# A change to a kernel

A Trainium2 kernel in raw Bass. Each change is traced through the code before it is run; then its result is given, and at the end why.

## The inputs

From the reference program:

~~~python
D_MODEL = 2048
BATCH = 1
SEQ = 128
DEPTH = 2
DEC_BATCH = 1
DEC_SEQ = 128
PAST_LEN = 128
GRID_W = 64
HEAD_DIM = 128
N_Q_HEADS = D_MODEL // HEAD_DIM
N_KV_HEADS = 4
Q_PER_KV = N_Q_HEADS // N_KV_HEADS
ATTN_WIDTH = N_Q_HEADS * HEAD_DIM
KV_WIDTH = N_KV_HEADS * HEAD_DIM
WINDOW = 128
BLOCK = 128
ROPE_BASE = 10000.0
SSD_WIDTH = 2 * D_MODEL
SSD_HEADDIM = 64
N_SSD_HEADS = SSD_WIDTH // SSD_HEADDIM
D_STATE = 128
N_SSD_GROUPS = 8
HEADS_PER_GROUP = N_SSD_HEADS // N_SSD_GROUPS
SSD_CHUNK = 128
D_CONV = 5
BC_WIDTH = N_SSD_GROUPS * D_STATE
CONV_WIDTH = SSD_WIDTH + 2 * BC_WIDTH
EPS = 1e-6
IN_SPLITS = (ATTN_WIDTH, KV_WIDTH, KV_WIDTH, ATTN_WIDTH, CONV_WIDTH, SSD_WIDTH, N_SSD_HEADS, N_SSD_HEADS, D_MODEL, D_MODEL)
IN_WIDTH = 19584
kernel_name = 'bidir_ssd_swa_hybrid_dit_step'
~~~

The reference program's inputs, by name, type and shape:

~~~text
x_prompt: float32 [1, 128, 2048]
x_sample: float32 [1, 128, 2048]
c: float32 [1, 2048]
cache_k: float32 [1, 2, 128, 4, 128]
cache_v: float32 [1, 2, 128, 4, 128]
state_ssm_fwd: float32 [1, 2, 64, 64, 128]
state_ssm_bwd: float32 [1, 2, 64, 64, 128]
c_ctx: float32 [2048]
norm_g: float32 [2, 2048]
w_mod: float32 [2, 2048, 6144]
b_mod: float32 [2, 6144]
w_in: float32 [2, 2048, 19584]
conv_w: float32 [2, 5, 6144]
conv_b: float32 [2, 6144]
attn_sink: float32 [2, 16]
a_log_fwd: float32 [2, 64]
a_log_bwd: float32 [2, 64]
dt_bias_fwd: float32 [2, 64]
dt_bias_bwd: float32 [2, 64]
d_skip: float32 [2, 64]
ssd_norm_g: float32 [2, 4096]
w_pa: float32 [2, 2048, 2048]
w_ps: float32 [2, 4096, 2048]
w_out: float32 [2, 2048, 2048]
final_norm_g: float32 [2048]
~~~

## The kernel

This version passes the check below. Parts that the changes do not touch are left out, as marked.

~~~python
from contextlib import ExitStack
import concourse.bass as bass
from concourse import mybir
F32 = mybir.dt.float32
F32R = mybir.dt.float32r
ACT = mybir.ActivationFunctionType
ALU = mybir.AluOpType
AX_X = mybir.AxisListType.X
P = 128
D_MODEL = 2048
DEPTH = 2
TOK = 128
# ... lines 13 to 17 left out
HP = 64
NH = SSD_WIDTH // HP
NG = 8
HG = NH // NG
D_STATE = 128
BC_WIDTH = NG * D_STATE
# ... lines 24 to 27 left out
KT = D_MODEL // P
# ... lines 29 to 36 left out
PH_BC = PH_DT + 1
PH_SSD = PH_BC + 4
PH_PS = PH_SSD + 2 * NG
# ... lines 40 to 43 left out
CHUNKS = PH_OUT + 4
U_BC = 0
U_SSD = U_BC + 2
U_PS = U_SSD + NG
# ... lines 48 to 51 left out
USES = U_OUT + 2
PHASES = 9
NQ = 17
K_ID, K_U, K_L, K_COS, K_SIN, K_MOD, K_SEL, K_WIDTH = 0, 128, 256, 384, 512, 640, 648, 712
# ... lines 56 to 59 left out
MOD_CHUNKS = tuple((layer, col) for layer in range(DEPTH) for col in range(6))
# ... lines 61 to 64 left out
    L, lc = divmod(c, CHUNKS)
# ... lines 66 to 70 left out
def raw_tiles():
    after, m = {}, GROUP_TILES
    for layer in range(DEPTH):
        base = 8 * layer * CHUNKS
# ... lines 75 to 103 left out
def raw_order():
    of_half, of_tile, n = [], {}, 0
    for half in range(8 * DEPTH * CHUNKS):
# ... lines 107 to 113 left out
HOLDS = dict([(n, ("half", i)) for i, n in enumerate(LOAD_OF_HALF)] + [(n, ("tile", i)) for i, n in LOAD_OF_TILE.items()])
def constants():
    import numpy as np
    k = np.zeros((P, K_WIDTH), np.float32)
    t = np.arange(P)
    k[:, K_ID:K_ID + P] = np.eye(P)
# ... lines 120 to 122 left out
    freqs = (np.float32(10000.0) ** (-np.arange(half, dtype=np.float32) / np.float32(half))).astype(np.float32)
    for sec, pos in enumerate((t // 64, t % 64)):
        ang = pos.astype(np.float32)[:, None] * freqs[None, :]
        for hf, sign in enumerate((-1.0, 1.0)):
            at = sec * 64 + hf * 32
            k[:, K_COS + at:K_COS + at + 32] = np.cos(ang)
            k[:, K_SIN + at:K_SIN + at + 32] = sign * np.sin(ang)
# ... lines 130 to 143 left out
    def wait(self, n=None):
        self.eng.wait_ge(self.sem, self.n if n is None else n)
    def reset(self):
        if self.n:
            self.eng.wait_ge(self.sem, self.n)
            self.eng.sem_clear(self.sem)
            self.n = 0
def layout(inputs):
    import numpy as np
    def halves(w):
        depth, rows, cols = w.shape
        return w.reshape(depth, rows // 256, 2, P, cols // N, N).transpose(0, 4, 1, 3, 2, 5).reshape(depth, cols // N, rows // 256, P, 2 * N)
    given = {k: np.asarray(v) for k, v in inputs.items()}
    w_in, w_mod = given["w_in"], given["w_mod"]
    given["w_in"] = halves(np.concatenate([w_in[:, :, :C_DT], w_in[:, :, C_GA:]], axis=2))
    given["w_dt"] = w_in[:, :, C_DT:C_GA].reshape(DEPTH, 1, D_MODEL // 256, 2, P, 2 * NH).transpose(0, 1, 2, 4, 3, 5)\
        .reshape(DEPTH, 1, D_MODEL // 256, P, 4 * NH)
    for name in ("w_ps", "w_pa", "w_out"):
        given[name] = halves(given[name])
# ... lines 163 to 168 stand in the diff
    with ExitStack() as ctx:
        def sb(name, shape, dt=F32):
            return ctx.enter_context(nc.sbuf_tensor(name, shape, dt))
        def sem(name):
            return ctx.enter_context(nc.semaphore(name))
        x_dram = nc.dram_tensor("x_scratch", (2, TOK, D_MODEL), F32).ap()
        gate_dram = nc.dram_tensor("gate_scratch", (2, D_MODEL), F32).ap()
        hT_h = sb("hT_h", [P, KT, 256], F32R)
        hT_l = sb("hT_l", [P, KT, 256], F32R)
        with nc.sbuf_tensor("Zt", [P, Z_SLOTS, MOD_N], F32) as place:
            Zt = place
        Z = sb("Z", [P, 2, 32, 256], F32R)
        yT_h, yT_l = Z[:, 0], Z[:, 1]
        aT_h, aT_l = Z[:, 0, 0:16], Z[:, 0, 16:32]
        mT_h, mT_l = Z[:, 1, 0:16], Z[:, 1, 16:32]
        raw = sb("raw", [P, SLOTS, 2 * N])
        w_h = sb("w_h", [P, 4, 2, N], F32R)
        w_l = sb("w_l", [P, 4, 2, N], F32R)
        X = sb("X", [P, 4096])
        x2 = X[:].rearrange("p (s n) -> p s n", s=2)
        xc = X[:, 0:1024]
        xt = X[:, 1024:2048].rearrange("p (s n) -> p s n", s=2)
        y = X[:, 2048:3072].rearrange("p (s n) -> p s n", s=2)
        zs = X[:, 3072:4096].rearrange("p (s n) -> p s n", s=2)
        arena = sb("arena", [P, 9472])
        used_to = [0]
        def part(n, at=None):
            at = used_to[0] if at is None else at
            used_to[0] = at + n
            assert used_to[0] <= 9472
            return arena[:, at:at + n]
        BCX = part(4352, 0).rearrange("p (t n) -> p t n", n=256)
        BC = BCX[:, 1:17]
        E = [part(512).rearrange("p (d s n) -> p d s n", d=2, s=2) for _ in range(2)]
        xw = part(1024).rearrange("p (d n) -> p d n", d=2)
# ... lines 204 to 211 stand in the diff
            return BCX[:, q:q + 2, :].rearrange("p d (s n) -> p d s n", s=2)
        def Bt(q):
            return BC[:, NG + q, 0:P]
        h32 = [part(1024, 1024 * i) for i in range(4)]
        sq_dump = part(512, 512)
        rows = part(512, 4096).rearrange("p (t n) -> p t n", t=4)
        arow, dtb = [part(2 * NH) for _ in range(2)]
        xT = part(4096, 5376)
        xn = part(4096, 5376).rearrange("p (s n) -> p s n", s=2)
        dtz, dte, dtu, dtd, dtv, dtT = [part(256, 5376 + 256 * i) for i in range(6)]
        kT = part(1536, 0).rearrange("p (g b n) -> p g b n", g=4, b=3)
        vA = part(1536).rearrange("p (b n) -> p b n", b=3)
        qt = part(1024).rearrange("p (s n) -> p s n", s=2)
        qT = part(1024).rearrange("p (s h n) -> p s h n", s=2, h=4)
        Pc = part(512).rearrange("p (h n) -> p h n", h=4)
        Pl = part(1024).rearrange("p (h n) -> p h n", h=4)
        kraw = Pc.rearrange("p h n -> p (h n)")
        PT = part(1536).rearrange("p (b n) -> p b n", b=3)
        rtmp = PT[:, 0]
        zaT = part(1024)
        sg = part(1024, 8448).rearrange("p (s n) -> p s n", s=2)
        m32 = part(1024, 0).rearrange("p (s n) -> p s n", s=2)
        gb = [part(1024, 1024 + 1024 * i).rearrange("p (s n) -> p s n", s=2) for i in range(2)]
        xch = [part(1024, 3072 + 1024 * i).rearrange("p (s n) -> p s n", s=2) for i in range(2)]
        fng = part(2048, 5376)
        sel32 = part(NH, 4864)
        modg = part(512, 0).rearrange("p (t n) -> p t n", t=2)
        gbias = part(512).rearrange("p (t n) -> p t n", t=2)
        cst = sb("cst", [P, K_SEL])
        ident, Umat, Lmat = cst[:, K_ID:K_ID + P], cst[:, K_U:K_U + P], cst[:, K_L:K_L + P]
        one = cst[0:P, K_U + P - 1:K_U + P]
        sel = sb("sel", [P, NH], F32R)
        cond = sb("cond", [P, KT, 32])
        modcol = sb("modcol", [P, DEPTH, 3, KT])
# ... lines 246 to 256 left out
        PM = ctx.enter_context(nc.psum_tensor("PM", [P, 4, 512], F32))
        A = ctx.enter_context(nc.psum_tensor("A", [P, 4, 512], F32))
# ... lines 259 to 267 left out
        act_chain, dve_chain, pool_chain = sem("act_chain"), sem("dve_chain"), sem("pool_chain")
        S = {}
        def s_(name):
            if name not in S:
                S[name] = sem(name)
            return S[name]
        me = [None]
        DMA = 16
# ... lines 276 to 289 left out
        def hi_half(act, c, i, n=N):
# ... lines 291 to 294 left out
            act.activation(w_h[:, k % RING, :, 0:n], half_raw(k, n), ACT.Copy).then_inc(hi_ready, 1)
# ... lines 296 to 300 left out
        def mm_half(pe, c, i, kind, banks, hi, lo, last=7):
# ... lines 302 to 309 left out
            for kk in range(2):
                kt, wh = 2 * i + kk, w_h[:, k % RING, kk, :]
                if kind == "tok":
# ... lines 313 to 322 left out
            for kk in range(2):
                kt, wl = 2 * i + kk, w_l[:, k % RING, kk, :]
                if kind == "tok":
# ... lines 326 to 351 left out
        def mod_evac(act, q):
            act.wait_ge(mod_used, KT * (q + 1))
            act.wait_ge(s_("modsb_read"), q)
            act.activation(modsb[:], A[:, 3, 0:256], ACT.Copy).then_inc(s_("mod_evac"), 1)
        def cols_out(q):
            return A[:, 0, 0:16] if q == 0 else A[:, 3, 256:272] if q < 4 else A[:, 2, 0:16]
        def mod_cols(pe, q):
            pe.wait_ge(s_("mod_evac"), q + 1)
            pe.wait_ge(s_("modsb_read"), q)
            for c in range(2):
                mm = pe.matmul(cols_out(q)[:, c * 8:(c + 1) * 8], modsb[:, c * P:(c + 1) * P], cst[:, K_MOD:K_MOD + 8],
# ... lines 363 to 387 left out
        def wait_alone(eng, semaphore, value):
            eng.wait_ge(semaphore, value)
            eng.sem_inc(wait_passed, 1)
# ... lines 391 to 396 left out
        def span(start, n):
            return slice(start, start + n) if isinstance(start, int) else bass.ds(start, n)
# ... lines 399 to 409 left out
        def _(sp):
            at = [0]
            def load(src):
# ... lines 413 to 415 left out
                sp.dma_start(raw[:, n % SLOTS, 0:src.shape[-1]], src).then_inc(raw_loaded[n % SLOTS], DMA)
# ... lines 417 to 437 left out
            sp.dma_start(cst[:], a["cst"][:, 0:K_SEL]).then_inc(s_("const_loaded"), DMA)
            for m in range(KT):
                tile_to_z(m)
            for L in range(DEPTH):
                base = L * CHUNKS
                for g in range(4):
                    for i in (2 * g, 2 * g + 1):
                        half(L, base + PH_DT, i, a["w_dt"], 0)
# ... lines 446 to 449 left out
                for g in range(NG):
                    chunk(L, base + PH_SSD + g * 2, a["w_in"], B_XBC + g)
                    chunk(L, base + PH_SSD + g * 2 + 1, a["w_in"], B_ZS + g)
# ... lines 453 to 475 left out
        def _(pe):
# ... lines 477 to 480 left out
            def halves(c, kind, par, use, hi, lo, steps, first=0, n_halves=8):
                bank_wait(pe, par, use)
                for i in range(n_halves):
                    mm_half(pe, c, i, kind, pair(par), hi, lo, last=n_halves - 1)
                    tiles_behind(K(c, i))
                    for step in steps.get(first + i, ()):
                        step()
            def transpose(out, in_):
                return pe.transpose(out, in_, ident[0:in_.shape[0], 0:in_.shape[0]])
# ... lines 490 to 498 left out
            def layer(L, more):
                base, ub = L * CHUNKS, L * USES
# ... lines 501 to 509 left out
                def x_T(q):
# ... lines 511 to 519 left out
                    src = xn if L else x2
                    for t in range(4):
                        for s in range(2):
                            mm = transpose(x_banks(q)[:, t // 2, (t % 2) * 256 + s * P:(t % 2) * 256 + (s + 1) * P],
                                           src[:, s, (4 * q + t) * P:(4 * q + t + 1) * P])
# ... lines 525 to 548 left out
                for at in range(8 * FIRST):
# ... lines 550 to 558 left out
                    if at == 2:
                        bank_wait(pe, 1, ub + U_BC)
                    if at == 4:
                        bank_wait(pe, 0, ub + U_BC)
                    mm_half(pe, c, i, "ch" if lc else "dt", bc_banks(lc - 1) if lc else A[:, 0:1, :], hT_h, hT_l)
# ... lines 564 to 585 left out
                    fp32(A[:, 3, 0:256].rearrange("p (d s n) -> p d s n", d=2, s=2)[:, 1], Lmat, SA[:, 10:12, :], False)
                    fp32(A[:, 3, 256:384].rearrange("p (d n) -> p d n", d=2), one.to_broadcast([P, P]),
                         SA[:, 8:12:2, :], False).then_inc(s_("acs_ready"), 1)
                    for ds in range(4):
                        for w in range(2):
                            mm = fp32(A[NH * w:NH * w + NH, 0, ds * P:(ds + 1) * P], SA[:, 8 + ds, :], (Umat, Lmat)[ds // 2], ds == 0)
                    mm.then_inc(s_("acsT_done"), 1)
                halves(base + PH_BC + 3, "ch", 1, ub + U_BC + 1, hT_h, hT_l, {3: [log_decays]})
                end_phase(pe)
                def cb(q):
                    if q == 0:
                        pe.wait_ge(s_("conv_silu"), L * 12 + 3)
                        pe.wait_ge(s_("H_ready"), L + 1)
                        pe.wait_ge(s_("tail_ready"), L + 1)
                    if q == 4:
                        pe.wait_ge(s_("conv_silu"), L * 12 + 4)
                    if q >= 4:
                        pe.wait_ge(s_(("cb_even", "cb_odd")[q % 2]), L * 4 + (q - 4) // 2 + 1)
# ... lines 604 to 624 stand in the diff
                    mm = pe.matmul(b, sel[:, q * HG + h:q * HG + h + 1].to_broadcast([P, P]), H[:].rearrange("p d s n -> p (d s n)"),
# ... lines 626 to 632 stand in the diff
                        mm = fp32(A[:, d, :], BC[:, NG + q, P:256], ST[:, d, :], True)
                    mm.then_inc(s_("yoff_done"), 1)
                def xt_T(q):
                    pe.wait_ge(s_("xc_ready"), L * NG + q + 1)
                    pe.wait_ge(bank_free[1], ub + U_SSD + q + 2)
                    for s in range(2):
                        for t in range(4):
                            mm = transpose(PM[:, 2 + s, t * P:(t + 1) * P], xc[:, t * 256 + s * P:t * 256 + (s + 1) * P])
                    mm.then_inc(s_("xt_T"), 1)
                def y_diag(q, h):
                    if h == 0:
                        pe.wait_ge(s_("yoff_read"), L * NG + q + 1)
                        pe.wait_ge(s_("xt_ready"), L * NG + q + 1)
                    pe.wait_ge(s_("M_ready"), (L * NG + q) * HG + h + 1)
                    for s in range(2):
                        mm = fp32(A[:, s, h * HP:(h + 1) * HP], E[h % 4][:, 0, s, :], xt[:, s, h * HP:(h + 1) * HP], h == 0)
                    mm.then_inc(s_("y_part"), 1)
                def y_T(q):
# ... lines 651 to 660 left out
                def final_states(q):
                    pe.wait_ge(s_("exp_done"), (L * NG + q) * HG + HG)
                    pe.wait_ge(s_("xw_ready"), L * NG + q + 1)
                    for d in range(2):
                        for t in range(4):
                            mm = fp32(A[:, 2 + d, t * P:(t + 1) * P], xw[:, d, t * P:(t + 1) * P], Bt(q), t == 0)
                    mm.then_inc(s_("stf_done"), 1)
                def banks_back(q):
                    pe.wait_ge(s_("xt_ready"), L * NG + q + 1)
                    if q:
                        pe.wait_ge(s_("yT_read"), L * NG + q)
                def ssd_steps(q):
                    st = {0: [], 1: [lambda: y_start(q)], 2: [lambda: xt_T(q)], 11: [lambda: final_states(q)]}
                    if q:
                        st[4] = [lambda: y_T(q - 1)]
                    for h in range(HG):
                        st[h] = [lambda h=h: decay(q, h)] + st.get(h, [])
                        st[4 + h] = st.get(4 + h, []) + [lambda h=h: y_diag(q, h)]
# ... lines 679 to 688 stand in the diff
                end_phase(pe)
                def y_ready(n):
                    pe.wait_ge(s_("yT_read"), L * NG + n + ONE)
                def ps_body(j, steps):
                    halves(base + PH_PS + j * 3, "tok", 0, ub + U_PS + j, hT_h, hT_l, steps)
                    halves(base + PH_PS + j * 3 + 1, "tok", 1, ub + U_PS + j, yT_h, yT_l, steps, first=8, n_halves=16)
                st = ssd_steps(NG - 1)
                st[18] = [lambda: y_T(NG - 1)]
                st[21] = [lambda: y_ready(NG)]
                ps_body(0, st)
                for j in range(1, 4):
                    ps_body(j, {})
                end_phase(pe)
                def k_T():
                    if L == 0:
                        pe.wait_ge(s_("modsb_read"), 7)
                    pe.wait_ge(s_("k_ready"), L + 1)
                    pe.wait_ge(s_("kv_loaded"), (L + 1) * 2 * DMA)
                    for b, src in enumerate((kraw, qt[:, 1], qt[:, 0])):
                        for h in range(N_KV):
                            mm = transpose(A[:, b, h * P:(h + 1) * P], src[:, h * P:(h + 1) * P])
                    mm.then_inc(s_("k_T"), 1)
                halves(base + PH_KV, "tok", 0, ub + U_KV, hT_h, hT_l, {5: [lambda: mod_cols(pe, 6)]} if L == 0 else {})
                halves(base + PH_KV + 1, "tok", 1, ub + U_KV, hT_h, hT_l, {7: [k_T]})
# ... lines 713 to 722 left out
                def scores(g):
# ... lines 724 to 726 left out
                    kTg = kT[:, span(g, 1), :, :].rearrange("p g b n -> p (g b n)")
# ... lines 728 to 747 left out
                def q_body(g, steps):
                    st = dict(steps)
                    st[13] = [lambda: q_scores(g)]
                    halves(base + PH_Q + g * 2, "tok", 0, ub + U_Q + g, hT_h, hT_l, st)
                    halves(base + PH_Q + g * 2 + 1, "ch", 1, ub + U_Q + g, hT_h, hT_l, st, first=8)
# ... lines 753 to 767 left out
                def pa_body(j, steps):
                    c = base + PH_PA + j * 2
                    halves(c, "tok", 0, ub + U_PA + j, hT_h, hT_l, steps)
                    halves(c + 1, "tok", 1, ub + U_PA + j, aT_h, aT_l, steps, first=8)
# ... lines 772 to 784 left out
                for j in range(4):
# ... lines 786 to 792 left out
                    halves(base + PH_OUT + j, "tok", j % 2, ub + U_OUT + j // 2, mT_h, mT_l, st)
                end_phase(pe)
            for layer_index in range(0, DEPTH - 1):
                layer(layer_index, True)
            layer(DEPTH - 1, False)
        @block.scalar
        def _(act):
# ... lines 800 to 802 left out
            def halves(c, steps, first=0, n_halves=8, n=N):
                for i in range(n_halves):
                    hi_half(act, c, i, n)
                    for step in steps.get(first + i, ()):
                        step()
            for s, v in enumerate((a["c_ctx"], a["c"][0])):
# ... lines 809 to 814 left out
            act.activation(modcol[:].rearrange("p l w k -> p (l w k)"), A[:, 1, 0:96], F.Copy).then_inc(s_("modcol_ready"), 1)
# ... lines 816 to 831 left out
            def layer(L, more):
                base = L * CHUNKS
                def params():
                    act.wait_ge(s_("rows_T"), L + 1)
                    act.activation(chw[:], A[:, 3, 0:320], F.Copy).then_inc(s_("chw_ready"), 1)
                    act.wait_ge(s_("small_loaded"), (L + 1) * 5 * DMA)
                    act.activation(arow, arow, F.Exp).then_inc(s_("arow_exp"), 1)
                def h_hi(q):
                    act.wait_ge(s_("h32_ready"), L * 4 + q + 1)
                    act.activation(hT_h[:, 4 * q:4 * q + 4].rearrange("p k n -> p (k n)"), h32[q], F.Copy)\
                        .then_inc(s_("hT_hi"), 1)
                def xT_copy(q):
                    act.wait_ge(s_("xn_T"), q + 1)
                    act.activation(xT[:, q * 1024:(q + 1) * 1024], x_banks(q).rearrange("p b n -> p (b n)"), F.Copy)\
                        .then_inc(s_("xT_copied"), 1)
                def dt_copy():
                    chunk_done(act, base + PH_DT)
                    act.activation(dtT, A[:, 0, 0:256], F.Copy).then_inc(s_("dt_copied"), 1)
# ... lines 850 to 870 left out
                def H_hi():
                    act.wait_ge(s_("acsT_done"), L + 1)
                    act.activation(H[:].rearrange("p d s n -> p (d s n)"), A[:, 0, :], F.Copy).then_inc(s_("H_hi"), 1)
# ... lines 874 to 880 left out
                if L == 0:
# ... lines 882 to 889 left out
                    act.activation(sel[:], sel32, F.Copy).then_inc(s_("const_cast"), 1)
                    h_hi(0)
                    for g in range(3):
                        st[8 * g + 6] = [lambda g=g: mod_evac(act, g + 1)]
                        st[8 * g + 7] = [lambda g=g: h_hi(g + 1)]
                else:
                    st[3] = [lambda: squares_x(3, L * 4), lambda: h_hi(0)]
                    st[4] = [lambda: h_hi(1)]
                    st[5] = [lambda: h_hi(2), lambda: mod_evac(act, 10)]
                    st[6] = [lambda: h_hi(3)]
                for at in range(8 * FIRST):
                    g, (lc, ii) = at // 8, divmod(at % 8, 2)
                    hi_half(act, base + lc, 2 * g + ii, N if lc else 2 * NH)
                    for step in st.get(at, ()):
                        step()
                end_phase(act)
                end_phase(act)
                halves(base + PH_BC + 3, st, first=32)
                def cb_odd(q):
# ... lines 909 to 917 stand in the diff
                        act.wait_ge(s_("yz_ready"), L * NG + q)
                    act.activation(zs[:], PM[:, 2:4, :], F.Silu).then_inc(bank_free[1], 1)
                def xt_evac(q):
                    act.wait_ge(s_("xt_T"), L * NG + q + 1)
                    if q:
                        act.wait_ge(s_("yD_ready"), L * NG + q)
                    act.activation(xt[:], PM[:, 2:4, :], F.Copy).then_inc(s_("xt_ready"), 1)
                def exp(q, h):
                    G = L * NG + q
                    act.wait_ge(s_("decay_done"), G * HG + h + 1)
                    if h >= 4:
                        act.wait_ge(s_("y_part"), G * HG + h - 3)
                    e = E[h % 4]
                    for d in range(2):
                        for s in range(2):
                            ins = act.activation(e[:, d, s, :], A[:, 2 + h % 2, (2 * d + s) * P:(2 * d + s + 1) * P],
                                                 F.Relu, scale=-1.0, bias=SA[:, 2 * d + s, q * HG + h:q * HG + h + 1])
                    ch.link(ins)
                    ch.wait()
                    act.activation(e, e, F.Exp, scale=-1.0).then_inc(s_("exp_done"), 1)
                def y_hi(q):
                    act.wait_ge(s_("yT_done"), L * NG + q + 1)
                    src = A[:, 0:2, :] if q == NG - 1 else PM[:, 2:4, :]
                    for t in range(4):
                        mm = act.activation(yT_h[:, q * 4 + t, :], src[:, t // 2, (t % 2) * 256:(t % 2 + 1) * 256], F.Copy,
                                            scale=chw[:, 288 + q * 4 + t:289 + q * 4 + t])
                    mm.then_inc(s_("y_hi"), 1)
                def stores(q):
                    act.wait_ge(s_("stf_done"), L * NG + q + 1)
                    act.activation(xw[:], A[:, 2:4, :], F.Copy).then_inc(s_("st_stored"), 1)
                def squares(q):
                    act.wait_ge(s_("yz_ready"), L * NG + q + 1)
                    for s in range(2):
                        if s:
                            ch.wait()
                        ch.link(act.activation(E[0].rearrange("p d s n -> p (d s n)"), y[:, s], F.Square, accum_out=ss[:, s:s + 1]))
# ... lines 954 to 960 stand in the diff
                        st[6] = st[6] + [lambda: y_hi(q - 1)]
                    return st
                def conv(g):
                    chunk_done(act, base + PH_SSD + g * 2)
                    act.wait_ge(s_("chw_ready"), L + 1)
                    act.wait_ge(s_("conv_silu"), L * 12 + 4 + g)
                    if g:
                        act.wait_ge(s_("xt_T"), L * NG + g)
                    for t in range(4):
                        mm = act.activation(xc[:, t * 256:(t + 1) * 256].rearrange("p (s n) -> p s n", s=2),
                                            psum_sub(pair(0), t), F.Identity,
                                            bias=taps(5, 4 * g + t), scale=taps(2, 4 * g + t))
                    mm.then_inc(s_("conv_center"), 1)
                def silu(g):
                    act.wait_ge(s_("conv_done"), L * 12 + 4 + g + 1)
                    ins = act.activation(xc, xc, F.Silu)
                    ins.then_inc(s_("xc_ready"), 1)
                    act.wait_ge(s_("xc_ready"), L * NG + g + 1)
                    act.sem_inc(s_("conv_silu"), 1)
                def ssd_body(g, steps):
                    st = {k: list(v) for k, v in steps.items()}
# ... lines 982 to 985 left out
                    halves(base + PH_SSD + g * 2, st)
                    halves(base + PH_SSD + g * 2 + 1, st, first=8)
                    ch.reset()
                ssd_body(0, {0: [decays], 3: [lambda: center(3)], 5: [lambda: bc_silu(3), lambda: end_phase(act)], 8: [lambda: cb_odd(1)], 10: [lambda: cb_odd(3)],
                             12: [lambda: cb_odd(5)], 14: [lambda: cb_odd(7)]})
# ... lines 991 to 993 left out
                def sigmoid(c, use):
                    chunk_done(act, c)
                    act.wait_ge(s_("sg_used"), L * 8 + use)
                    act.wait_ge(s_("y_part"), (L + 1) * NG * HG)
# ... lines 998 to 1000 left out
                def ps_body(j, steps):
                    st = {k: list(v) for k, v in steps.items()}
# ... lines 1003 to 1005 left out
                    halves(base + PH_PS + j * 3 + 1, st, first=8, n_halves=16)
# ... lines 1007 to 1016 left out
                def k_evac():
                    after_phase(act, L, 5)
                    chunk_done(act, base + PH_KV)
                    act.activation(qt[:, 0], PM[:, 0], F.Copy).then_inc(s_("kc_ready"), 1)
                def kT_evac():
                    act.wait_ge(s_("k_T"), L + 1)
                    act.activation(kT[:].rearrange("p g b n -> p b g n"),
                                   A[:, 0:3, :].rearrange("p b (g n) -> p b g n", g=4), F.Copy).then_inc(s_("kT_ready"), 1)
                    chunk_done(act, base + PH_KV + 1)
                    act.wait_ge(s_("kv_loaded"), (L + 1) * 2 * DMA)
                    act.activation(vA[:, 2], PM[:, 2], F.Copy)
                    act.activation(vA[:, 1], PM[:, 3], F.Copy).then_inc(bank_free[1], 1)
# ... lines 1029 to 1033 left out
                def q_evac(g):
                    chunk_done(act, base + PH_Q + g * 2)
                    act.wait_ge(s_("q_T"), L * 4 + g + ONE)
                    act.activation(qt[:, 0], PM[:, 0], F.Copy).then_inc(s_("qc_ready"), 1)
                def qT_evac(g):
                    act.wait_ge(s_("q_T"), L * 4 + g + 1 + ONE)
                    act.wait_ge(s_("scores_done"), L * 4 + g + ONE)
                    act.activation(qT[:].rearrange("p s h n -> p s (h n)"), A[:, 0:2, :], F.Copy).then_inc(s_("qT_ready"), 1)
# ... lines 1042 to 1051 left out
                def attn_steps(q):
                    G = L * 4 + q
                    def pT_evac():
                        act.wait_ge(s_("p_T"), G + 1 + ONE)
                        act.activation(PT[:], A[:, 0:3, :], F.Copy).then_inc(s_("PT_ready"), 1)
# ... lines 1057 to 1059 left out
                    def a_hi():
                        act.wait_ge(s_("a_read"), G + 1 + ONE)
                        act.activation(aT_h[:, span(q * 4, 4), :],
                                       zaT.rearrange("p (k n) -> p k n", k=4), F.Copy).then_inc(s_("a_hi"), 1)
                    return {1: [lambda: qT_evac(q)], 3: [lambda: soft(q)], 7: [pT_evac], 10: [a_hi]}
                def q_body(g, steps):
                    st = {k: list(v) for k, v in steps.items()}
                    st[11] = [lambda: q_evac(g)]
                    halves(base + PH_Q + g * 2, st)
                    halves(base + PH_Q + g * 2 + 1, st, first=8)
# ... lines 1070 to 1073 left out
                def m_hi(q):
                    act.wait_ge(s_("m_T"), L * 4 + q + 1 + ONE)
                    act.activation(mT_h[:, span(q * 4, 4), :],
                                   m_banks(q).rearrange("p b (k n) -> p (b k) n", k=2), F.Copy).then_inc(s_("m_hi"), 1)
                def pa_body(j, steps):
                    c = base + PH_PA + j * 2
                    st = {k: list(v) for k, v in steps.items()}
                    st[11] = [lambda: sigmoid(c, j + 4)] + st.get(11, [])
                    halves(c, st)
                    halves(c + 1, st, first=8)
# ... lines 1084 to 1105 left out
            for layer_index in range(0, DEPTH - 1):
                layer(layer_index, True)
            layer(DEPTH - 1, False)
            squares_x(3, DEPTH * 4)
            act.wait_ge(s_("rstd_ready"), DEPTH + 1)
            act.wait_ge(s_("xg_ready"), 3)
            for t in range(2):
                act.activation(x2[:, 1, 768 * t:768 * (t + 1)], x2[:, 1, 768 * t:768 * (t + 1)], F.Copy, scale=rstd[:, 1:2])\
                    .then_inc(s_("y_act"), 1)
        @block.vector
        def _(dve):
            me[0] = "dve"
            ch = Chain(dve, dve_chain)
            def halves(c, steps, first=0, n_halves=8, n=N):
                for i in range(n_halves):
                    lo_half(dve, c, i, n)
                    for step in steps.get(first + i, ()):
                        step()
# ... lines 1124 to 1130 left out
            def rope(src, out):
                x = src.rearrange("p (h c f w) -> p h c f w", h=4, c=2, f=2)
                cos = cst[:, K_COS:K_COS + P].rearrange("p (c f w) -> p c f w", c=2, f=2)
                sin = cst[:, K_SIN:K_SIN + P].rearrange("p (c f w) -> p c f w", c=2, f=2)
                r = rtmp.rearrange("p (h c f w) -> p h c f w", h=4, c=2, f=2)
                ov = out.rearrange("p (h n) -> p h n", h=4)
                tt(ov, src.rearrange("p (h n) -> p h n", h=4),
                   cst[:, K_COS:K_COS + P].unsqueeze(1).to_broadcast([P, 4, P]), ALU.mult)
# ... lines 1139 to 1146 left out
            def conv_taps(banks, tile, freed, which=(0, 1, 3, 4)):
# ... lines 1148 to 1151 left out
                for j in which:
                    d = j - 2
                    lo_, hi_ = max(0, -d), TOK - max(0, d)
                    for t, (acc, u) in enumerate(at):
# ... lines 1156 to 1170 left out
            def resid(L, j, par):
# ... lines 1172 to 1177 left out
                tt(x2[:, :, span(j * (2 * N) + par * N, N)], gb[par][:], xch[par][:], ALU.add).then_inc(s_("xnew"), 1)
            def layer(L, more):
                base, ub = L * CHUNKS, L * USES
# ... lines 1181 to 1188 left out
                def h(q):
# ... lines 1190 to 1193 left out
                    for t in range(4):
                        for s in range(2):
                            at = t * 256 + s * P
                            kt = 4 * q + t
                            src = x_banks(q)[:, t // 2, at % 512:at % 512 + P] if L else xT[:, q * 1024 + at:q * 1024 + at + P]
                            ins = dve.tensor_scalar(h32[q][:, at:at + P], src, mcol[:, s, 1, kt:kt + 1], mcol[:, s, 0, kt:kt + 1],
                                                    ALU.mult, ALU.add)
                    ins.then_inc(s_("h32_ready"), 1)
                def h_lo(q):
                    dve.wait_ge(s_("hT_hi"), L * 4 + q + 1)
                    hs = hT_h[:, 4 * q:4 * q + 4].rearrange("p k n -> p (k n)")
                    tt(hT_l[:, 4 * q:4 * q + 4].rearrange("p k n -> p (k n)"), h32[q], hs.bitcast(F32), ALU.subtract)\
# ... lines 1206 to 1237 left out
                def conv_bc(k, half):
# ... lines 1239 to 1242 left out
                    if half:
                        dve.wait_ge(bank_free[par], ub + U_BC + use + 2)
# ... lines 1245 to 1298 left out
                halves(base + PH_BC + 3, st, first=32)
                ch.reset()
                def cb_even(q):
                    dve.wait_ge(s_("cb_done"), L * NG + q + 1)
                    dve.tensor_copy(BC[:, q, :], A[:, q % 4, 0:256])
                    dve.tensor_copy(Bt(q), A[:, q % 4, 256:384]).then_inc(s_("cb_even"), 1)
                def masked(q):
                    if q == 0:
                        dve.wait_ge(s_("cb_even"), L * 4 + 4)
                        dve.wait_ge(s_("cb_odd"), L * 4 + 4)
                    for d, mask in enumerate((Umat, Lmat)):
                        ins = tt(CBm(q)[:, d], CB(q), mask.unsqueeze(1).to_broadcast([P, 2, P]), ALU.mult)
                    ch.link(ins)
                def M(q, h):
                    dve.wait_ge(s_("exp_done"), (L * NG + q) * HG + h + 1)
                    if h == 0:
                        ch.wait()
                    e = E[h % 4]
                    ev = e.rearrange("p d s n -> p (d s) n")
                    ch.link(tt(ev, ev, SA[:, 4:8, q * HG + h].unsqueeze(2).to_broadcast([P, 4, P]), ALU.mult))
# ... lines 1319 to 1322 left out
                def y_off(q):
                    dve.wait_ge(s_("yoff_done"), L * NG + q + 1)
                    hv = "p (h n) -> p h n"
                    for d, to in enumerate((yo, yo_b)):
                        ins = tt(to.rearrange(hv, h=HG), A[:, d, :].rearrange(hv, h=HG),
                                 SA[:, 14 + d, q * HG:(q + 1) * HG].unsqueeze(2).to_broadcast([P, HG, HP]), ALU.mult)
# ... lines 1329 to 1331 left out
                def add_y(q):
                    G = L * NG + q
                    dve.wait_ge(s_("yD_ready"), G + 1)
                    dve.wait_ge(s_("y_part"), G * HG + HG)
# ... lines 1336 to 1339 left out
                    dve.wait_ge(bank_free[1], ub + U_SSD + q + 2)
# ... lines 1341 to 1346 left out
                def y_lo(q):
                    dve.wait_ge(s_("y_hi"), L * NG + q + 1)
                    src = A[:, 0:2, :] if q == NG - 1 else PM[:, 2:4, :]
                    for t in range(4):
                        ins = dve.scalar_tensor_tensor(out=yT_l[:, q * 4 + t, :], in0=src[:, t // 2, (t % 2) * 256:(t % 2 + 1) * 256],
# ... lines 1352 to 1354 left out
                def ssd_steps(q):
# ... lines 1356 to 1359 left out
                    for h in range(HG):
# ... lines 1361 to 1366 left out
                def conv_2(g):
                    conv_taps(pair(0), 4 * g, bank_free[0], (3, 4))
                    dve.wait_ge(bank_free[0], ub + U_SSD + g + 2)
                    dve.sem_inc(s_("conv_done"), 1)
                def ssd_body(g, steps):
                    st = {k: list(v) for k, v in steps.items()}
                    st[11] = [lambda: conv_1(g)] + st.get(11, [])
                    st[12] = [lambda: conv_2(g)] + st.get(12, [])
                    halves(base + PH_SSD + g * 2, st)
                    halves(base + PH_SSD + g * 2 + 1, st, first=8)
                    ch.reset()
                ssd_body(0, {2: [decay_dt], 4: [lambda: conv_bc(3, 0), lambda: conv_bc(3, 1)], 5: [lambda: end_phase(dve)], 7: [lambda: cb_even(0)], 9: [lambda: cb_even(2)],
                             11: [lambda: cb_even(4)], 13: [lambda: cb_even(6)]})
# ... lines 1380 to 1382 left out
                def gate_s(q):
# ... lines 1384 to 1386 left out
                    cs = span(q * N, N)
# ... lines 1388 to 1391 left out
                def ps_body(j, steps):
                    halves(base + PH_PS + j * 3, steps)
                    halves(base + PH_PS + j * 3 + 1, steps, first=8, n_halves=16)
# ... lines 1395 to 1431 left out
                def maxima(g):
# ... lines 1433 to 1437 left out
                    sk = sink[:, span(g * 4, 4)]
# ... lines 1439 to 1454 left out
                def attn_steps(q):
                    G = L * 4 + q
                    def a_mul():
                        dve.wait_ge(s_("o_done"), G + 1 + ONE)
                        dve.wait_ge(bank_free[1], ub + U_Q + q + 2)
# ... lines 1460 to 1464 left out
                        sl = span(q * 4, 4)
# ... lines 1466 to 1468 left out
                def q_body(g, steps):
                    st = {k: list(v) for k, v in steps.items()}
                    st[12] = [lambda: q_rope(g)]
                    halves(base + PH_Q + g * 2, st)
                    halves(base + PH_Q + g * 2 + 1, st, first=8)
# ... lines 1474 to 1483 left out
                def merge(q):
# ... lines 1485 to 1491 left out
                    cs = span(q * N, N)
                    tt(m32[:], m32[:], x2[:, :, cs], ALU.add).then_inc(s_("m_ready"), 1)
                def m_lo(q):
                    dve.wait_ge(s_("m_hi"), L * 4 + q + 1)
                    sl = span(q * 4, 4)
                    tt(mT_l[:, sl, :], m_banks(q).rearrange("p b (k n) -> p (b k) n", k=2), mT_h[:, sl, :].bitcast(F32),
                       ALU.subtract).then_inc(s_("mT_ready"), 1)
                def pa_body(j, steps):
                    c = base + PH_PA + j * 2
                    halves(c, steps)
                    halves(c + 1, steps, first=8)
# ... lines 1503 to 1526 left out
            for layer_index in range(0, DEPTH - 1):
                layer(layer_index, True)
            layer(DEPTH - 1, False)
            x_rstd(DEPTH + 1)
# ... lines 1531 to 1539 left out
        def _(pool):
            me[0] = "pool"
            ch = Chain(pool, pool_chain)
            for L in range(DEPTH):
# ... lines 1544 to 1547 left out
            for s, v in enumerate((a["x_prompt"][0], a["x_sample"][0])):
                pool.dma_start(x2[:, s], v).then_inc(s_("x_loaded"), DMA)
            pool.dma_start(sel32, a["cst"][:, K_SEL:K_WIDTH]).then_inc(s_("masks_loaded"), DMA)
# ... lines 1551 to 1561 left out
            def layer(L, more):
                after_phase(pool, L, 0)
                if L == 0:
                    wait_alone(pool, s_("mod_evac"), 4)
                cv = a["conv_w"][L].rearrange("j (t c) -> (j t) c", c=P)
                pool.dma_start(rows[0:120, 0], cv[0:120, :]).then_inc(s_("rows_loaded"), DMA)
                pool.dma_start(rows[0:120, 1], cv[120:240, :]).then_inc(s_("rows_loaded"), DMA)
                pool.dma_start(rows[0:48, 2], a["conv_b"][L].rearrange("(t c) -> t c", c=P)).then_inc(s_("rows_loaded"), DMA)
                pool.dma_start(rows[48:80, 2], a["ssd_norm_g"][L].rearrange("(t c) -> t c", c=P)).then_inc(s_("rows_loaded"), DMA)
                def bcast(v, n):
                    return v.unsqueeze(0).to_broadcast([P, n])
                for d, (al, db) in enumerate((("a_log_fwd", "dt_bias_fwd"), ("a_log_bwd", "dt_bias_bwd"))):
                    pool.dma_start(arow[:, d * NH:(d + 1) * NH], bcast(a[al][L], NH)).then_inc(s_("small_loaded"), DMA)
                    pool.dma_start(dtb[:, d * NH:(d + 1) * NH], bcast(a[db][L], NH)).then_inc(s_("small_loaded"), DMA)
                pool.dma_start(SA[:, 16, :], bcast(a["d_skip"][L], NH)).then_inc(s_("small_loaded"), DMA)
                pool.dma_start(sink[:], bcast(a["attn_sink"][L], N_Q)).then_inc(s_("sink_loaded"), DMA)
                ch.reset()
                end_phase(pool)
                end_phase(pool)
                end_phase(pool)
# ... lines 1582 to 1590 stand in the diff
                    if q:
                        wait_alone(pool, s_("st_out"), G * DMA)
                        wait_alone(pool, s_("st_out_b"), G * DMA)
                    for d in range(2):
                        ins = pool.tensor_tensor(xw[:, d].rearrange(hv, h=HG), xt[:, 0].rearrange(hv, h=HG),
                                                 SA[:, 12 + d, q * HG:(q + 1) * HG].unsqueeze(2).to_broadcast([P, HG, HP]), ALU.mult)
                    ins.then_inc(s_("xw_ready"), 1)
                    if q:
                        wait_alone(pool, s_("yT_done"), G)
                    for s in range(2):
                        ins = pool.tensor_tensor(y[:, s].rearrange(hv, h=HG), xt[:, s].rearrange(hv, h=HG),
# ... lines 1602 to 1608 stand in the diff
                        dst = o[st][0, L, span(q * HG, HG)].rearrange("h r n -> (h r) n").rearrange("(t p) n -> p t n", p=P)
                        pool.dma_start(dst, xw[:, d].rearrange("p (t n) -> p t n", t=4)).then_inc(s_(("st_out", "st_out_b")[d]), DMA)
                    rms(G + 1, SSD_WIDTH // NG, "yss_ready", "yrstd_ready")
                    ch.reset()
                load_states(0)
                for g in range(NG):
                    ssd_group(g)
                wait_alone(pool, s_("st_out"), (L + 1) * NG * DMA)
                wait_alone(pool, s_("st_out_b"), (L + 1) * NG * DMA)
                end_phase(pool)
                for half in range(2):
                    for j in range(4):
                        col = 2 * D_MODEL + half * MOD_N + j * 256
                        pool.dma_start(gbias[32 * j:32 * j + 2, half], a["b_mod"][L, col:col + 256].unsqueeze(0).to_broadcast([2, 256]))\
                            .then_inc(s_("gbias_loaded"), DMA)
                for half in range(2):
                    wait_alone(pool, s_("modsb_read"), (4 if L == 0 else 10) + half + 1)
                    for j in range(4):
# ... lines 1627 to 1671 left out
                    x_store(3)
                if more:
                    wait_alone(pool, s_("x_stored"), (L + 1) * 8 * DMA)
                end_phase(pool)
            for layer_index in range(0, DEPTH - 1):
                layer(layer_index, True)
            layer(DEPTH - 1, False)
            wait_alone(pool, s_("y_out"), 6 * DMA)
_INS = ["x_prompt", "x_sample", "c", "cache_k", "cache_v", "state_ssm_fwd", "state_ssm_bwd", "c_ctx", "norm_g", "w_mod",
        "b_mod", "w_in", "conv_w", "conv_b", "attn_sink", "a_log_fwd", "a_log_bwd", "dt_bias_fwd", "dt_bias_bwd", "d_skip",
        "ssd_norm_g", "w_pa", "w_ps", "w_out", "final_norm_g"]
_OUTS = [("y_prompt", (1, TOK, D_MODEL)), ("y_sample", (1, TOK, D_MODEL)),
         ("k_out", (1, DEPTH, TOK, N_KV, HEAD_DIM)), ("v_out", (1, DEPTH, TOK, N_KV, HEAD_DIM)),
         ("state_f_out", (1, DEPTH, NH, HP, D_STATE)), ("state_b_out", (1, DEPTH, NH, HP, D_STATE))]
def kernel(**inputs):
    import numpy as np
    import concourse.bacc as bacc
    from concourse.bass_utils import run_bass_kernel_spmd
# ... lines 1690 to 1696 stand in the diff
    o = {n: nc.dram_tensor(f"out_{n}", s, F32, kind="ExternalOutput").ap() for n, s in _OUTS}
    build(nc, a, o)
    r = run_bass_kernel_spmd(nc, [arrays], core_ids=[0])
    return tuple(r.results[0][f"out_{n}"] for n, _ in _OUTS)
~~~

## The check

Each version is built for the chip and then run in the instruction-level simulator with its race detector on. The run must end, and the outputs must be finite and agree with the reference within bounds. A version can fail by a data race, a semaphore race, a deadlock, NaN or inf, wrong values, a read of memory that it has not written, or a refusal by the build. The simulator fills memory that was never written with NaN and refuses most reads of bytes that still belong to an earlier tile.

## Change 1, to the kernel above

~~~diff
--- before.py
+++ after.py
@@ -163,6 +163,8 @@
     shift, scale, gate = [w_mod[:, :, i * D_MODEL:(i + 1) * D_MODEL].reshape(DEPTH, D_MODEL, -1, n) for i, n in enumerate((N, N, MOD_N))]
     columns = np.concatenate([np.concatenate([shift, scale], axis=3), gate], axis=2)
     given["w_mod"] = columns.reshape(DEPTH, KT, P, 6, MOD_N).transpose(0, 3, 1, 2, 4)
+    both = np.stack([given["state_ssm_fwd"][0], given["state_ssm_bwd"][0]], axis=1)
+    given["states"] = both.reshape(DEPTH, 2, NG, HG * HP, D_STATE).transpose(0, 2, 4, 1, 3).reshape(DEPTH, NG, D_STATE, 2 * HG * HP)
     given["cst"] = constants()
     return given
 def build(nc, a, o):
@@ -204,8 +206,7 @@
         ST = part(1024).rearrange("p (d n) -> p d n", d=2)
         yo = part(512)
         yo_b = part(512)
-        stload = part(1024).rearrange("p (d t n) -> p d t n", d=2, t=4)
-        E += [stload[:, i].rearrange("p t n -> p (t n)").rearrange("p (d s n) -> p d s n", d=2, s=2) for i in range(2)]
+        E += [part(512).rearrange("p (d s n) -> p d s n", d=2, s=2) for _ in range(2)]
         def CB(q):
             return BC[:, q, :].rearrange("p (s n) -> p s n", s=2)
         def CBm(q):
@@ -604,21 +605,14 @@
                     for s in range(2):
                         fp32(A[:, q % 4, s * P:(s + 1) * P], BC[:, q, s * P:(s + 1) * P], BC[:, NG + q, s * P:(s + 1) * P], s == 0)
                     fp32(A[:, q % 4, 256:384], BC[:, q, 0:P], ident, False).then_inc(s_("cb_done"), 1)
-                def states_T(q):
-                    if q == 0:
-                        pe.wait_ge(s_("cb_even"), L * 4 + 4)
-                        pe.wait_ge(s_("cb_odd"), L * 4 + 4)
-                    else:
-                        pe.wait_ge(s_("st_stored"), L * NG + q)
-                    pe.wait_ge(s_("st_loaded"), (L * NG + q + 1) * 2 * DMA)
-                    for d in range(2):
-                        for t in range(4):
-                            mm = transpose(A[:, 2 + d, t * P:(t + 1) * P], stload[:, d, t])
-                    mm.then_inc(s_("stT_done"), 1)
                 def decay(q, h):
                     if h == 0:
                         pe.wait_ge(s_("H_ready"), L + 1)
-                        pe.wait_ge(s_("ST_ready"), L * NG + q + 1)
+                        if q == 0:
+                            pe.wait_ge(s_("cb_even"), L * 4 + 4)
+                            pe.wait_ge(s_("cb_odd"), L * 4 + 4)
+                        else:
+                            pe.wait_ge(s_("st_stored"), L * NG + q)
                     if h >= 2:
                         pe.wait_ge(s_("exp_done"), (L * NG + q) * HG + h - 1)
                     b = A[:, 2 + h % 2, :]
@@ -626,7 +620,7 @@
                                    start=True, stop=True, skip_group_check=True)
                     mm.then_inc(s_("decay_done"), 1)
                 def y_start(q):
-                    pe.wait_ge(s_("ST_ready"), L * NG + q + 1)
+                    pe.wait_ge(s_("st_loaded"), (L * NG + q + 1) * DMA)
                     if q:
                         pe.wait_ge(s_("y_read"), L * NG + q)
                     for d in range(2):
@@ -679,10 +673,8 @@
                     st[7] = st[7] + [lambda: banks_back(q)]
                     return st
                 def ssd_body(g, steps):
-                    st = dict(steps)
-                    st[14] = [lambda: states_T(g)]
-                    halves(base + PH_SSD + g * 2, "ch", 0, ub + U_SSD + g, hT_h, hT_l, st)
-                    halves(base + PH_SSD + g * 2 + 1, "tok", 1, ub + U_SSD + g, hT_h, hT_l, st, first=8)
+                    halves(base + PH_SSD + g * 2, "ch", 0, ub + U_SSD + g, hT_h, hT_l, steps)
+                    halves(base + PH_SSD + g * 2 + 1, "tok", 1, ub + U_SSD + g, hT_h, hT_l, steps, first=8)
                 ssd_body(0, {4 + q: [lambda q=q: cb(q)] for q in range(NG)})
                 for g in range(1, NG):
                     ssd_body(g, ssd_steps(g - 1))
@@ -909,9 +901,6 @@
                     act.wait_ge(s_("cb_done"), L * NG + q + 1)
                     act.activation(BC[:, q, :], A[:, q % 4, 0:256], F.Copy)
                     act.activation(Bt(q), A[:, q % 4, 256:384], F.Copy).then_inc(s_("cb_odd"), 1)
-                def ST_copy(q):
-                    act.wait_ge(s_("stT_done"), L * NG + q + 1)
-                    act.activation(ST[:], A[:, 2:4, :], F.Copy).then_inc(s_("ST_ready"), 1)
                 def z_silu(q):
                     chunk_done(act, base + PH_SSD + q * 2 + 1)
                     if q:
@@ -954,7 +943,7 @@
                     ch.wait()
                     act.activation(sm[:, 0, 0:2], ss[:], F.Copy).then_inc(s_("yss_ready"), 1)
                 def ssd_steps(q):
-                    st = {0: [lambda: ST_copy(q)], 1: [lambda: z_silu(q)], 3: [lambda: xt_evac(q)], 13: [lambda: stores(q)]}
+                    st = {1: [lambda: z_silu(q)], 3: [lambda: xt_evac(q)], 13: [lambda: stores(q)]}
                     for h in range(HG):
                         st[2 + h] = [lambda h=h: exp(q, h)] + st.get(2 + h, [])
                     if q:
@@ -1582,9 +1571,7 @@
                 after_phase(pool, L, 3)
                 hv = "p (h n) -> p h n"
                 def load_states(q):
-                    for d, st in enumerate(("state_ssm_fwd", "state_ssm_bwd")):
-                        src = a[st][0, L, span(q * HG, HG)].rearrange("h r n -> (h r) n").rearrange("(t p) n -> p t n", p=P)
-                        pool.dma_start(stload[:, d], src).then_inc(s_("st_loaded"), DMA)
+                    pool.dma_start(ST.rearrange("p d n -> p (d n)"), a["states"][L, q]).then_inc(s_("st_loaded"), DMA)
                 def ssd_group(q):
                     G = L * NG + q
                     wait_alone(pool, s_("xt_ready"), G + 1)
@@ -1602,7 +1589,7 @@
                                                  SA[:, 16, q * HG:(q + 1) * HG].unsqueeze(2).to_broadcast([P, HG, HP]), ALU.mult)
                     ins.then_inc(s_("yD_ready"), 1)
                     if q < NG - 1:
-                        wait_alone(pool, s_("y_part"), G * HG + HG)
+                        wait_alone(pool, s_("yoff_done"), G + 1)
                         load_states(q + 1)
                     wait_alone(pool, s_("st_stored"), G + 1)
                     for d, st in enumerate(("state_f_out", "state_b_out")):
@@ -1690,7 +1677,7 @@
     nc = bacc.Bacc("TRN2", target_bir_lowering=False, num_devices=1, dynamic_dma_scratch_size=8192)
     arrays, a = {}, {}
     inputs = layout(inputs)
-    for name in _INS + ["w_dt", "cst"]:
+    for name in [n for n in _INS if not n.startswith("state_ssm")] + ["states", "w_dt", "cst"]:
         v = np.ascontiguousarray(inputs[name])
         arrays[f"in_{name}"] = v
         a[name] = nc.dram_tensor(f"in_{name}", v.shape, F32, kind="ExternalInput").ap()
~~~

### Trace

1. Hunks in order.
- `layout`: builds `given["states"]` by stack, reshape and transpose.
- Arena: `stload` goes; `E += [part(512)...]` twice.
- PE: `states_T` goes; `decay(q, 0)` trades `ST_ready` for `cb_even`/`cb_odd` or `st_stored`; A banks 2 and 3.
- PE: `y_start` waits `st_loaded` at `(L*NG+q+1)*DMA`.
- PE: `ssd_body` drops step 14.
- ACT: `ST_copy` goes.
- ACT: step 0 of `ssd_steps` goes.
- Pool: `load_states` is one DMA straight into `ST`.
- Pool: the reload waits on `yoff_done` instead of `y_part`.
- Host list: the two state inputs are replaced by `states`.

2. Layout values. `given["state_ssm_fwd"][0]` is (2, 64, 64, 128), as the old `a[st][0, L, span(q*HG, HG)]` implies. Stacking on axis 1 gives (2, 2, 64, 64, 128). The reshape gives (2, 2, 8, 512, 128), and `transpose(0, 2, 4, 1, 3)` gives (2, 8, 128, 2, 512), flattened to (2, 8, 128, 1024). So `a["states"][L, q][n, d*512 + r]` is state d, row r of group q, column n. The old route loaded row t*128+p into `stload[p, d, t]` and transposed it to column t*128+p of bank 2+d, so `ST[n, d, t*128+p]` held the same element. The values agree.

3. Names and shapes. `v.shape` is (2, 8, 128, 1024), and indexing by `[L, q]` gives [128, 1024]. `ST.rearrange("p d n -> p (d n)")` is [128, 1024] and contiguous. Both sides are fp32, so the Pool-issued DMA has no cast. Each partition row is 4096 contiguous bytes, and the DMA touches SBUF only, which is legal. The printed readers of the state inputs were only `load_states`, so their absence from `a` hurts no printed line.

4. Arena addresses. `BCX` takes 0 to 4352, the first two E tiles end at 5376, `xw` at 6400, `ST` at 7424, `yo` at 7936, `yo_b` at 8448. The new E tiles are 8448 to 9472, exactly the old `stload`, and `assert used_to[0] <= 9472` holds with equality. E[2] and E[3] do not move.

5. What else lives at 6400 to 7424? `dtv` is 6400 to 6656 and `dtT` is 6656 to 6912; `xT`/`xn` (5376 to 9472) cover it too, and `Pl`, `PT` and `fng` reach into it in later phases. The first load used to write 8448 upward, and `ST` was written much later by ACT. Now `load_states(0)` writes `ST` right after `after_phase(pool, L, 3)`. Is a reader of `dtv` or `dtT` still running? ACT runs `decays` at step 0 of `ssd_body(0)` and its third `end_phase(act)` at step 5. DVE runs `decay_dt` at step 2 and its third `end_phase(dve)` at step 5. Pool calls `end_phase` three times before the wait. Counting PE's later calls (SSD, then PS) against `after_phase(act, L, 5)` in `k_evac` fits a meaning of "three phases ended". So the wait sits after the dt work in program order. The bodies of `end_phase` and `decays` are left out; whether the increment also waits for completion is not visible. This stays the weakest link.

6. Reload of `ST`. The only printed reader is `y_start`, `fp32(A[:, d, :], BC[:, NG + q, P:256], ST[:, d, :], True)`, whose last matmul increments `yoff_done`. Pool waits for G+1 before overwriting. As the Trainium skill states, matmuls complete in issue order, so both d reads are done by then. `final_states` reads `xw` and `Bt`, not `ST`.

7. `st_loaded` counts. L=0: q=0 needs 16, q=3 needs 64, q=7 needs 128; L=1, q=0 needs 144 and q=7 needs 256. One DMA per group gives 16 each, 8 groups a layer. DMA q+1 is issued only after `yoff_done` for q, which itself follows the wait on `st_loaded` for q, so two loads never share the semaphore in flight; the full 16 means all data landed.

8. A banks 2 and 3 before `decay`. At q=0 the waits `cb_even` and `cb_odd` at L*4+4 mean all eight evacuations of banks 0 to 3 are finished, and step 0 precedes `y_start` at step 1, so banks 0 and 1 are covered as well. At q=3, `st_stored` at L*8+3 means `stores(2)` has read `A[:, 2:4]`. The `exp(q-1, 6)` and `exp(q-1, 7)` reads are covered because `final_states(q-1)` waited for `exp_done` up to HG. `decay(q, 1)` sits behind the h=0 wait.

9. The removed order on E. Formerly the load waited on all of `y_part`, and `decay(q, 0)` came behind that through `ST_ready`. `exp(q, h)` for h below 4 has no `y_part` wait of its own. May `exp(3, 0)` overwrite E[0] while `y_diag(2, 4)` reads it? `exp(3, 0)` waits `decay_done`, from a matmul in `ssd_body(4)`, while `y_diag(2, 7)` was issued in `ssd_body(3)` at step 11, and matmuls complete in order. Besides, ACT runs `z_silu(3)` at step 1, before `exp` at step 2, and it waits `yz_ready` at L*8+3, which comes after `add_y(2)` with its wait on `y_part` to `G*HG + HG`. That closes it twice over.

10. Other users of the old `y_part` wait in Pool. Afterwards Pool waits `st_stored`, stores `xw`, runs `rms`, and in the next group waits `xt_ready`, `st_out` and `yT_done` before writing `xw` and `y`. Group 7 never had the `y_part` wait, so nothing following in that body can lean on it. `xt_evac(q)` overwrites `xt`, and follows `xt_T(q)` on PE, issued after `y_diag(q-1, 7)`, plus `yD_ready` for Pool's reads.

11. Deadlock. Group 0: Pool loads, then waits `xt_ready`; PE in `ssd_body(1)` passes `decay(0, 0)` and `y_start(0)` with 16 in `st_loaded`, then `xt_T(0)`. Pool writes `xw` and `y`, passes `yoff_done`, loads group 1, and waits `st_stored`, which needs only `xw_ready`. Group 1: `decay(1, 0)` needs `stores(0)` from ACT step 13 of the earlier body. Group 7: `decay(7, 0)` in `ps_body(0)` needs `stores(6)` from `ssd_body(7)`; no reload follows. No cycle appears.

12. Dropped step keys. PE's `ssd_body` hands `steps` on, and `steps.get(first + i, ())` tolerates gaps. ACT's dict now lacks key 0; the printed edits touch keys 2 to 9 and `st[6]`, which exist. Lines 982 to 985 and 1003 to 1005 are left out and cannot be checked for a use of key 0. `stT_done` and `ST_ready` have no printed waiter left.

13. Weighing. Values, counts, banks and reuse of `ST` and E all close. The riskiest new access is the first DMA into `ST` over `dtv`/`dtT`; the line that closes it is `after_phase(pool, L, 3)` with the third `end_phase` at step 5 behind `decays` and `decay_dt`. Should that fail, it would be a data race. The forecast is a pass.

Verdict before the run: it passes the check (chance of passing: 83 in 100).

### Result

The version passed the check. It also gave the right result on a Trainium2 chip.

## Why change 1 passed

A near version failed with a data race:

~~~text
RaceCondition: Single-core race (core 0)
READ(arena) without proper synchronization with prior op WRITE(arena) which is Activation instruction #678, but this READ is only synchronized with Activation instructions through #677.
Prior Instruction I-21892 : ACT Activation wait:S[y_part]>=64 out=[dt.float32@arena_set+8448:[[9472, 128], [1, 1024]]] in=[dt.float32@PM_set:[[2048, 128], [1, 1024]], 0, 1, 0] func=ActivationFunctionType.Sigmoid  update:S[sg_ready]++1
[cut]
~~~

From that version to this one:

~~~diff
--- before.py
+++ after.py
@@ -202,9 +202,10 @@
         BCX = part(4352, 0).rearrange("p (t n) -> p t n", n=256)
         BC = BCX[:, 1:17]
-        E = [part(512).rearrange("p (d s n) -> p d s n", d=2, s=2) for _ in range(4)]
+        E = [part(512).rearrange("p (d s n) -> p d s n", d=2, s=2) for _ in range(2)]
         xw = part(1024).rearrange("p (d n) -> p d n", d=2)
         ST = part(1024).rearrange("p (d n) -> p d n", d=2)
         yo = part(512)
         yo_b = part(512)
+        E += [part(512).rearrange("p (d s n) -> p d s n", d=2, s=2) for _ in range(2)]
         def CB(q):
             return BC[:, q, :].rearrange("p (s n) -> p s n", s=2)
~~~

The arena could most easily break where `sg = part(1024, 8448)` reuses 8448 to 9472. Its writer, the Sigmoid activation, also waits for `chunk_done` and `sg_used`, but the wait that covers the SSD buffers is `act.wait_ge(s_("y_part"), (L + 1) * NG * HG)`, which is 64 at L = 0. The rule comes from the code: `y_part` counts `y_diag`, the last PE read of an E tile. So an SSD buffer may lie under `sg` only if its last use is over by that count, as it is for E[2] and E[3].

This version keeps that. After `yo_b` ends at 8448, `E += [part(512)...` puts E[2] and E[3] at 8448 to 9472, the bytes `stload` held before. `yo` and `yo_b` stay at 7424 to 8448, clear of `sg`.

In the near version all four E tiles come first (4352 to 6400). `xw` ends at 7424, `ST` at 8448, and `yo` and `yo_b` fall on 8448 to 9472. The message shows that Sigmoid, `wait:S[y_part]>=64`, writing 1024 elements at 8448, followed by an arena read synchronized with ACT only through #677, not #678. The reader is cut away. It is likely DVE's `add_y(7)` reading `yo` or `yo_b`: `add_y` waits for `y_part` at `G * HG + HG`, also 64 there, so the same count releases both. The lines of `add_y` that do the reading are left out.

Changing the E line is what moved those buffers.

The trace in hindsight. The forecast was right. Step 4 decided the layout: its addresses recount correctly, and "E[2] and E[3] do not move" is the fact that saves this version. But neither it nor any later step names `sg` at 8448 or the Sigmoid's `y_part` wait, so the near version's risk went unseen.

Step 11 is false in "waits `st_stored`, which needs only `xw_ready`". `stores` waits `stf_done`, and `final_states` waits `exp_done` at `(L * NG + q) * HG + HG` as well as `xw_ready`. No cycle follows. Step 3 is false in "the DMA touches SBUF only": its source is the DRAM tensor behind `a["states"][L, q]`; what holds is that no PSUM is involved.

Step 5's meaning of `end_phase` and `after_phase` and step 9's point where `yz_ready` is raised rest on left-out lines, and step 12 leaves lines unchecked. The simulator's pass settles those doubts for the simulator; the chip result is one correct run.

To carry over. When an edit to a bump-allocated arena replaces or reorders a `part` call, recompute which buffers lie under every fixed-address alias such as `sg`, and check that a wait (the alias writer's own or an earlier one on its engine) or a drain orders the alias writer after the last use of each of those buffers.
